# Re-ordering of the first-expert token selection against the placement steps in the pipelined tail of the mixer output loop

A Trainium2 kernel in Tile, reviewed for correctness before it was run.

## The reference

~~~python
import math
import jax
import jax.numpy as jnp
from jax import lax
import numpy as np
D_MODEL = 1024
BATCH = 1
SEQ = 512
DEPTH = 2
GRID_W = 64
CTX_LEN = 256
N_MIXERS = 3
N_HEADS = 16
N_KV_HEADS = 4
HEAD_DIM = 64
Q_PER_KV = N_HEADS // N_KV_HEADS
WINDOW = 128
ATTN_BLOCK = 128
ATTN_SCALE = HEAD_DIM ** -0.5
ROPE_BASE = 10000.0
ROPE_FREQS = HEAD_DIM // 4
CHUNK = 128
GMLP_WIDTH = D_MODEL
GMLP_GROUPS = 8
GMLP_GROUP_DIM = GMLP_WIDTH // GMLP_GROUPS
CONV_WIDTH = 3
N_EXPERTS = 16
N_EXPERT_GROUPS = 4
EXPERTS_PER_GROUP = N_EXPERTS // N_EXPERT_GROUPS
TOP_K = 2
D_EXPERT = 512
MOE_BLOCK = 128
ALPHA = (2 * DEPTH) ** 0.25
BETA = (8 * DEPTH) ** -0.25
LN_EPS = 1e-5
kernel_name = "hybrid_dit_interleaved_moe"
def layer_norm(x, g, b):
    xf = x.astype(jnp.float32)
    mu = jnp.mean(xf, axis=-1, keepdims=True)
    var = jnp.mean(jnp.square(xf - mu), axis=-1, keepdims=True)
    y = (xf - mu) * lax.rsqrt(var + LN_EPS) * g.astype(jnp.float32) + b.astype(jnp.float32)
    return y.astype(x.dtype)
def modulate(h, shift, scale):
    return h * (1 + scale) + shift
def axial_rope_tables(L, dtype):
    rows = L // GRID_W
    row = jnp.repeat(jnp.arange(rows), GRID_W).astype(jnp.float32)
    col = jnp.tile(jnp.arange(GRID_W), rows).astype(jnp.float32)
    freqs = jnp.power(ROPE_BASE, -jnp.arange(ROPE_FREQS, dtype=jnp.float32) / ROPE_FREQS)
    ar = row[:, None] * freqs[None, :]
    ac = col[:, None] * freqs[None, :]
    ang = jnp.concatenate([ar, ar, ac, ac], axis=-1)
    return jnp.cos(ang).astype(dtype), jnp.sin(ang).astype(dtype)
def apply_axial_rope(x, cos, sin):
    L = x.shape[1]
    bshape = (1, L) + (1,) * (x.ndim - 3) + (HEAD_DIM,)
    xr = x.reshape(x.shape[:-1] + (2, 2, ROPE_FREQS))
    rot = jnp.stack([-xr[..., 1, :], xr[..., 0, :]], axis=-2).reshape(x.shape)
    return x * cos.reshape(bshape) + rot * sin.reshape(bshape)
def qkv_project(h, w_qkv, with_q):
    B, L, _ = h.shape
    qd = N_HEADS * HEAD_DIM
    kd = N_KV_HEADS * HEAD_DIM
    if with_q:
        y = h @ w_qkv
        q = y[..., :qd].reshape(B, L, N_KV_HEADS, Q_PER_KV, HEAD_DIM)
        kv = y[..., qd:]
    else:
        q = None
        kv = h @ w_qkv[:, qd:]
    k = kv[..., :kd].reshape(B, L, N_KV_HEADS, HEAD_DIM)
    v = kv[..., kd:].reshape(B, L, N_KV_HEADS, HEAD_DIM)
    return q, k, v
def windowed_attention(q, k, v, kc, vc, sink):
    B, L = q.shape[:2]
    nb = L // ATTN_BLOCK
    n_loc = 3 * ATTN_BLOCK
    n_ctx = kc.shape[1]
    pad = ((0, 0), (ATTN_BLOCK, ATTN_BLOCK), (0, 0), (0, 0))
    kp = jnp.pad(k, pad)
    vp = jnp.pad(v, pad)
    qb = jnp.moveaxis(q.reshape(B, nb, ATTN_BLOCK, N_KV_HEADS, Q_PER_KV, HEAD_DIM), 1, 0)
    sink_col = jnp.broadcast_to(sink[None, :, :, None, None], (B, N_KV_HEADS, Q_PER_KV, ATTN_BLOCK, 1))
    offs_q = jnp.arange(ATTN_BLOCK)
    offs_k = jnp.arange(n_loc)
    def block(args):
        qblk, n = args
        kblk = lax.dynamic_slice_in_dim(kp, n * ATTN_BLOCK, n_loc, axis=1)
        vblk = lax.dynamic_slice_in_dim(vp, n * ATTN_BLOCK, n_loc, axis=1)
        qpos = n * ATTN_BLOCK + offs_q
        kpos = (n - 1) * ATTN_BLOCK + offs_k
        valid = ((jnp.abs(kpos[None, :] - qpos[:, None]) <= WINDOW)
                 & (kpos >= 0)[None, :] & (kpos < L)[None, :])
        s_loc = jnp.einsum("bqkgd,bskd->bkgqs", qblk, kblk, preferred_element_type=jnp.float32) * ATTN_SCALE
        s_loc = jnp.where(valid, s_loc, -jnp.inf)
        s_ctx = jnp.einsum("bqkgd,bckd->bkgqc", qblk, kc, preferred_element_type=jnp.float32) * ATTN_SCALE
        p = jax.nn.softmax(jnp.concatenate([s_loc, s_ctx, sink_col], axis=-1), axis=-1).astype(v.dtype)
        o = (jnp.einsum("bkgqs,bskd->bqkgd", p[..., :n_loc], vblk)
             + jnp.einsum("bkgqc,bckd->bqkgd", p[..., n_loc:n_loc + n_ctx], vc))
        return o
    out = lax.map(block, (qb, jnp.arange(nb)))
    return jnp.moveaxis(out, 0, 1).reshape(B, L, N_HEADS * HEAD_DIM)
def context_attention(qc, kc, vc, sink):
    B, C = qc.shape[:2]
    s = jnp.einsum("bqkgd,bckd->bkgqc", qc, kc, preferred_element_type=jnp.float32) * ATTN_SCALE
    sink_col = jnp.broadcast_to(sink[None, :, :, None, None], (B, N_KV_HEADS, Q_PER_KV, C, 1))
    p = jax.nn.softmax(jnp.concatenate([s, sink_col], axis=-1), axis=-1).astype(vc.dtype)
    o = jnp.einsum("bkgqc,bckd->bqkgd", p[..., :C], vc)
    return o.reshape(B, C, N_HEADS * HEAD_DIM)
def attention_mixer(hc, hl, w_qkv, w_o, sink, cos, sin, want_ctx):
    ql, kl, vl = qkv_project(hl, w_qkv, True)
    ql = apply_axial_rope(ql, cos, sin)
    kl = apply_axial_rope(kl, cos, sin)
    qc, kc, vc = qkv_project(hc, w_qkv, want_ctx)
    sink_f = sink.astype(jnp.float32).reshape(N_KV_HEADS, Q_PER_KV)
    yl = windowed_attention(ql, kl, vl, kc, vc, sink_f) @ w_o
    yc = context_attention(qc, kc, vc, sink_f) @ w_o if want_ctx else None
    return yc, yl
def chunk_gmlp(h, w_in, b_in, ln_g, ln_b, w_s, b_s, w_out):
    B, L, _ = h.shape
    n = L // CHUNK
    z = jax.nn.gelu(h @ w_in + b_in)
    u, v = z[..., :GMLP_WIDTH], z[..., GMLP_WIDTH:]
    v = layer_norm(v, ln_g, ln_b).reshape(B, n, CHUNK, GMLP_GROUPS, GMLP_GROUP_DIM)
    s = jnp.einsum("gpq,bnqgc->bnpgc", w_s, v) + b_s[None, None, :, :, None]
    return (u * s.reshape(B, L, GMLP_WIDTH)) @ w_out
def short_gated_conv(h, w_in, w_conv, w_out):
    D = h.shape[-1]
    proj = h @ w_in
    gb, gc, z = proj[..., :D], proj[..., D:2 * D], proj[..., 2 * D:]
    z = gc * z
    zp = jnp.pad(z, ((0, 0), (1, 1), (0, 0)))
    zc = w_conv[0] * zp[:, :-2] + w_conv[1] * zp[:, 1:-1] + w_conv[2] * zp[:, 2:]
    return (gb * zc) @ w_out
def routed_moe(h, router_w, router_bias, w1, w3, w2):
    T, D = h.shape
    s = jax.nn.sigmoid(jnp.dot(h, router_w, preferred_element_type=jnp.float32))
    s_sel = s + router_bias.astype(jnp.float32)
    grp_score = lax.top_k(s_sel.reshape(T, N_EXPERT_GROUPS, EXPERTS_PER_GROUP), TOP_K)[0].sum(-1)
    g = jnp.argmax(grp_score, axis=-1)
    in_group = (jnp.arange(N_EXPERTS) // EXPERTS_PER_GROUP)[None, :] == g[:, None]
    _, idx = lax.top_k(jnp.where(in_group, s_sel, -jnp.inf), TOP_K)
    sc = jnp.take_along_axis(s, idx, axis=-1)
    gate = sc / jnp.sum(sc, axis=-1, keepdims=True)
    N = T * TOP_K
    e_flat = idx.reshape(N).astype(jnp.int32)
    tok = jnp.repeat(jnp.arange(T, dtype=jnp.int32), TOP_K)
    counts = jnp.bincount(e_flat, length=N_EXPERTS)
    padded = (counts + MOE_BLOCK - 1) // MOE_BLOCK * MOE_BLOCK
    pad_end = jnp.cumsum(padded)
    pad_start = pad_end - padded
    start = jnp.cumsum(counts) - counts
    order = jnp.argsort(e_flat, stable=True)
    e_sorted = e_flat[order]
    dest = pad_start[e_sorted] + jnp.arange(N, dtype=jnp.int32) - start[e_sorted]
    n_blocks = -(-N // MOE_BLOCK) + N_EXPERTS
    P = n_blocks * MOE_BLOCK
    row_tok = jnp.full((P,), T, jnp.int32).at[dest].set(tok[order])
    row_gate = jnp.zeros((P,), jnp.float32).at[dest].set(gate.reshape(N)[order])
    blk_expert = jnp.minimum(
        jnp.searchsorted(pad_end, jnp.arange(n_blocks, dtype=jnp.int32) * MOE_BLOCK, side="right"),
        N_EXPERTS - 1)
    h_pad = jnp.concatenate([h, jnp.zeros((1, D), h.dtype)], axis=0)
    xs = h_pad[row_tok].reshape(n_blocks, MOE_BLOCK, D)
    def expert_block(args):
        xb, e = args
        return (jax.nn.silu(xb @ w1[e]) * (xb @ w3[e])) @ w2[e]
    ys = lax.map(expert_block, (xs, blk_expert)).reshape(P, D)
    out = jax.ops.segment_sum(ys * row_gate[:, None].astype(ys.dtype), row_tok, num_segments=T + 1)
    return out[:T]
def setup_inputs(seed: int = 0) -> dict:
    key = jax.random.key(seed)
    keys = jax.random.split(key, 32)
    kgen = (keys[i] for i in range(32))
    D = D_MODEL
    def nrm(shape, scale):
        return jax.random.normal(next(kgen), shape, jnp.float32) * scale
    n_a = len(range(0, DEPTH, N_MIXERS))
    n_b = len(range(1, DEPTH, N_MIXERS))
    n_c = len(range(2, DEPTH, N_MIXERS))
    qkv_width = (N_HEADS + 2 * N_KV_HEADS) * HEAD_DIM
    return {
        "x": nrm((BATCH, SEQ, D), 1.0),
        "c": nrm((BATCH, D), 1.0),
        "ctx": nrm((BATCH, CTX_LEN, D), 1.0),
        "c_ctx": nrm((D,), 1.0),
        "w_mod": nrm((DEPTH, D, 6 * D), 0.5 * D ** -0.5),
        "b_mod": nrm((DEPTH, 6 * D), 0.02),
        "ln1_g": 1.0 + nrm((DEPTH, D), 0.02),
        "ln1_b": nrm((DEPTH, D), 0.02),
        "ln2_g": 1.0 + nrm((DEPTH, D), 0.02),
        "ln2_b": nrm((DEPTH, D), 0.02),
        "router_w": nrm((D, N_EXPERTS), D ** -0.5),
        "router_bias": nrm((N_EXPERTS,), 0.01),
        "moe_w1": nrm((DEPTH, N_EXPERTS, D, D_EXPERT), D ** -0.5),
        "moe_w3": nrm((DEPTH, N_EXPERTS, D, D_EXPERT), D ** -0.5),
        "moe_w2": nrm((DEPTH, N_EXPERTS, D_EXPERT, D), BETA * D_EXPERT ** -0.5),
        "a_w_qkv": nrm((n_a, D, qkv_width), D ** -0.5),
        "a_w_o": nrm((n_a, N_HEADS * HEAD_DIM, D), BETA * (N_HEADS * HEAD_DIM) ** -0.5),
        "a_sink": nrm((n_a, N_HEADS), 0.5),
        "b_w_in": nrm((n_b, D, 2 * GMLP_WIDTH), D ** -0.5),
        "b_b_in": nrm((n_b, 2 * GMLP_WIDTH), 0.02),
        "b_ln_g": 1.0 + nrm((n_b, GMLP_WIDTH), 0.02),
        "b_ln_b": nrm((n_b, GMLP_WIDTH), 0.02),
        "b_w_s": nrm((n_b, GMLP_GROUPS, CHUNK, CHUNK), 0.5 * CHUNK ** -0.5),
        "b_b_s": 1.0 + nrm((n_b, CHUNK, GMLP_GROUPS), 0.02),
        "b_w_out": nrm((n_b, GMLP_WIDTH, D), BETA * GMLP_WIDTH ** -0.5),
        "c_w_in": nrm((n_c, D, 3 * D), D ** -0.5),
        "c_w_conv": nrm((n_c, CONV_WIDTH, D), CONV_WIDTH ** -0.5),
        "c_w_out": nrm((n_c, D, D), BETA * D ** -0.5),
    }
def reference(x, c, ctx, c_ctx, w_mod, b_mod, ln1_g, ln1_b, ln2_g, ln2_b,
              router_w, router_bias, moe_w1, moe_w3, moe_w2,
              a_w_qkv, a_w_o, a_sink,
              b_w_in, b_b_in, b_ln_g, b_ln_b, b_w_s, b_b_s, b_w_out,
              c_w_in, c_w_conv, c_w_out):
    B, L, D = x.shape
    C = ctx.shape[1]
    cos, sin = axial_rope_tables(L, x.dtype)
    silu_c = jax.nn.silu(c)
    silu_cc = jax.nn.silu(c_ctx)
    for i in range(DEPTH):
        kind, j = i % N_MIXERS, i // N_MIXERS
        want_ctx = i < DEPTH - 1
        mod_l = (silu_c @ w_mod[i] + b_mod[i])[:, None, :]
        mod_c = (silu_cc @ w_mod[i] + b_mod[i])[None, None, :]
        sh_a, sc_a, g_a, sh_f, sc_f, g_f = jnp.split(mod_l, 6, axis=-1)
        csh_a, csc_a, cg_a, csh_f, csc_f, cg_f = jnp.split(mod_c, 6, axis=-1)
        hl = modulate(x, sh_a, sc_a)
        hc = modulate(ctx, csh_a, csc_a)
        if kind == 0:
            yc, yl = attention_mixer(hc, hl, a_w_qkv[j], a_w_o[j], a_sink[j], cos, sin, want_ctx)
        elif kind == 1:
            gm = (b_w_in[j], b_b_in[j], b_ln_g[j], b_ln_b[j], b_w_s[j], b_b_s[j], b_w_out[j])
            yl = chunk_gmlp(hl, *gm)
            yc = chunk_gmlp(hc, *gm) if want_ctx else None
        else:
            sc_w = (c_w_in[j], c_w_conv[j], c_w_out[j])
            yl = short_gated_conv(hl, *sc_w)
            yc = short_gated_conv(hc, *sc_w) if want_ctx else None
        x = layer_norm(ALPHA * x + g_a * yl, ln1_g[i], ln1_b[i])
        if want_ctx:
            ctx = layer_norm(ALPHA * ctx + cg_a * yc, ln1_g[i], ln1_b[i])
        hl = modulate(x, sh_f, sc_f)
        if want_ctx:
            hc = modulate(ctx, csh_f, csc_f)
            tokens = jnp.concatenate([hc.reshape(-1, D), hl.reshape(-1, D)], axis=0)
        else:
            tokens = hl.reshape(-1, D)
        y = routed_moe(tokens, router_w, router_bias, moe_w1[i], moe_w3[i], moe_w2[i])
        x = layer_norm(ALPHA * x + g_f * y[-B * L:].reshape(B, L, D), ln2_g[i], ln2_b[i])
        if want_ctx:
            ctx = layer_norm(ALPHA * ctx + cg_f * y[:B * C].reshape(B, C, D), ln2_g[i], ln2_b[i])
    return x
_drawn_inputs = setup_inputs
def setup_inputs(seed=0):
    import zlib
    import numpy as np
    out = dict(_drawn_inputs(seed))
    spreads = {}
    factors = {'ctx': 5.907,
     'b_mod': 3.123,
     'a_sink': 64.0,
     'b_b_in': 8.0,
     'b_ln_g': 64.0,
     'b_ln_b': 64.0,
     'b_b_s': 38.935,
     'router_bias': 2.708}
    for name, (base, spread) in spreads.items():
        noise = np.random.default_rng([zlib.crc32(name.encode()), seed]).standard_normal(out[name].shape)
        drawn = base * np.exp(spread * noise) if base else spread * noise
        out[name] = jnp.asarray(drawn.astype(out[name].dtype))
    for name, factor in factors.items():
        out[name] = (out[name] * factor).astype(out[name].dtype)
    return out
~~~

## The kernel before

This version read memory that it had not written, or went out of bounds:

~~~text
RuntimeError: Attempt to read data for sbuf tensor oh0_729_3281 (id: 532) accessed memory that's potentially conflicting with
  - zt_682_3027 (line 93, id: 493)
~~~

Parts that the change does not touch are left out, as marked.

~~~python
import math
from contextlib import ExitStack, contextmanager
import concourse.bass as bass
import concourse.tile as tile
from concourse import mybir
from concourse._compat import with_exitstack
F32 = mybir.dt.float32
F32R = mybir.dt.float32r
BF = mybir.dt.bfloat16
I32 = mybir.dt.int32
AF = mybir.ActivationFunctionType
OP = mybir.AluOpType
AX = mybir.AxisListType
ALPHA = 4.0 ** 0.25
EPS = 1e-5
D = 1024
T = 512
NT = 4
E = 16
NB, NX = 23, 14
NEG = -1.0e30
OOB = 16384.0
MD = 2
PRE = 4
MLS, MLR = 6, 12
NS, NP, NU = 28, 12, 8
C_ID, C_COS, C_SIN, C_T16, C_PAIR, C_MISC, C_IOTA, C_KEEP = 0, 128, 384, 640, 896, 912, 944, 1072
C_MP, C_MN, C_TRI, C_SEL, C_SELX, C_END = 1072, 1200, 1328, 1456, 1584, 1712
def make_consts():
# ... lines 30 to 41 left out
    sgn = np.tile(np.concatenate([-np.ones(16), np.ones(16)]), 2)[None, :]
# ... lines 43 to 58 left out
def hybrid_kernel(ctx: ExitStack, tc: tile.TileContext, A, out, dbg=None, stop=None):
    nc = tc.nc
    dbg = dbg or {}
    V, SC, PE, GP, SP = nc.vector, nc.scalar, nc.tensor, nc.gpsimd, nc.sync
    cst = ctx.enter_context(tc.tile_pool(name="cst", bufs=1))
    S = ctx.enter_context(tc.tile_pool(name="s", bufs=NS))
    XP = ctx.enter_context(tc.tile_pool(name="xp", bufs=6))
    sm = ctx.enter_context(tc.tile_pool(name="sm", bufs=1))
    ps = ctx.enter_context(tc.tile_pool(name="ps", bufs=2, space=bass.MemoryType.PSUM))
    dr = ctx.enter_context(tc.tile_pool(name="dr", bufs=1, space=bass.MemoryType.DRAM))
# ... lines 69 to 73 left out
    def slot(shape, dt=F32, nm="s"):
        return S.tile(shape, dt, name=f"{nm}{nid()}", tag="s")
    def xslot(shape, dt=F32, nm="x"):
        return XP.tile(shape, dt, name=f"{nm}{nid()}", tag="x")
    def pslot():
        return PP[0].tile([128, 640], F32, name=f"P{nid()}", tag="P")
    def hslot(shape, dt=F32, nm="h"):
        return PP[0].tile(shape, dt, name=f"{nm}{nid()}", tag="h")
    def uslot(shape, dt=F32, nm="u"):
        return PP[0].tile(shape, dt, name=f"{nm}{nid()}", tag="u")
    def psA():
        return ps.tile([128, 1024], F32, name=f"pa{nid()}", tag="A", bufs=2)
    def psB():
        return ps.tile([128, 512], F32, name=f"pb{nid()}", tag="B", bufs=2)
    def psT(dt=F32):
        return ps.tile([128, 512], dt, name=f"pt{nid()}", tag="T", bufs=2)
    def small(shape, dt=F32, nm="m", bufs=2):
        return sm.tile(shape, dt, name=f"{nm}_{nid()}", tag=nm, bufs=bufs)
    def tt2(shape, dt=F32, nm="t"):
        return sm.tile(shape, dt, name=f"{nm}_{nid()}", tag="t2", bufs=9)
# ... lines 94 to 118 left out
    KSPLIT = ("qkv", "wo", "moe", "winv", "winu", "wout")
    raws, pairs, wdma = {}, {}, [None]
    issued, nsplit = [0], [0]
    LS, LR = [4], [8]
# ... lines 123 to 150 left out
    def fetch(l, c, j):
        R = RT[l]
# ... lines 153 to 198 left out
    zero = cst.tile([128, 128], F32, name="zero")
    GP.memset(zero, 0.0)
    cc = cst.tile([128, C_KEEP], F32, name="cc")
# ... lines 202 to 204 left out
    cvec = cst.tile([128, 16], F32, name="cvec")
    SC.dma_start(cvec, A["cvec"])
    bcol = cst.tile([128, 2, 48], F32, name="bcol")
    SC.dma_start(bcol, A["bcol"])
    sinkv = cst.tile([128, 16], F32, name="sinkv")
    SC.dma_start(sinkv, A["sink"].to_broadcast([128, 16]))
    rb = cst.tile([128, 16], F32, name="rb")
    SC.dma_start(rb, A["rbias"].to_broadcast([128, 16]))
    rw = cst.tile([128, 8, 16], F32, name="rw")
    SC.dma_start(rw, A["rw"])
    binu = cst.tile([128, 8], F32, name="binu")
    SC.dma_start(binu, A["binu"])
    binv, g2, b2 = [], [], []
    gcol = cst.tile([128, 16], F32, name="gcol")
    SC.dma_start(gcol, A["gcol"])
    lncol = cst.tile([128, 2, 4, 8], F32, name="lncol")
    SC.dma_start(lncol, A["lncol"])
    onesf = cst.tile([128, 128], F32, name="onesf")
    GP.memset(onesf, 1.0)
    idf = cc[:, C_ID:C_ID + 128]
    cs = cst.tile([128, 8, 32], F32, name="cs")
    SC.activation(cs[:, :, 0:16], cvec[:, 0:8, None].to_broadcast([128, 8, 16]), AF.Silu)
    SC.activation(cs[:, :, 16:32], cvec[:, 8:16, None].to_broadcast([128, 8, 16]), AF.Silu)
    sel2 = cst.tile([128, 2], F32R, name="sel2")
    V.tensor_copy(sel2[:, 0:1], ct[:, C_SEL - C_KEEP:C_SEL - C_KEEP + 1])
    V.tensor_copy(sel2[:, 1:2], ct[:, C_SELX - C_KEEP:C_SELX - C_KEEP + 1])
    idr = cst.tile([128, 128], F32R, name="idr")
    V.tensor_copy(idr, idf)
    idb = cst.tile([128, 128], BF, name="idb")
    V.tensor_copy(idb, idf)
    mk = cst.tile([128, 2, 128], BF, name="mk")
    V.tensor_copy(mk.rearrange("p a b -> p (a b)"), ct[:, C_MP - C_KEEP:C_MP - C_KEEP + 256])
    iotab = cst.tile([128, 128], BF, name="iotab")
    V.tensor_copy(iotab, cc[:, C_IOTA:C_IOTA + 128])
    trib = cst.tile([128, 128], BF, name="trib")
    V.tensor_copy(trib, ct[:, C_TRI - C_KEEP:C_TRI - C_KEEP + 128])
    onesb = cst.tile([128, 128], BF, name="onesb")
    V.memset(onesb, 1.0)
    selr = cst.tile([128, 128], F32R, name="selr")
    V.tensor_copy(selr, ct[:, C_SEL - C_KEEP:C_SEL - C_KEEP + 128])
    nsink = cst.tile([128, 16], F32, name="nsink")
    V.tensor_scalar(nsink, sinkv, -1.0, None, op0=OP.mult)
    aux = cst.tile([128, 4, 4], BF, name="aux")
# ... lines 248 to 251 left out
    mdr = dr.tile([8, D], F32, name="mdr")
    hdr = dr.tile([T, D], F32, name="hdr")
    ydr = dr.tile([NB * 128, D], F32, name="ydr")
    mcol = cst.tile([128, 16, 2], F32, name="mcol")
    mv = [cst.tile([128, 48], F32, name=f"mv{l}") for l in range(2)]
# ... lines 257 to 324 left out
    PP = [att.enter_context(tc.tile_pool(name="ph", bufs=8))]
# ... lines 326 to 441 left out
    OT = {}
    LR[0] = 6
    def att_unit(t, p, prev):
# ... lines 445 to 448 left out
        P = {}
# ... lines 450 to 478 left out
    def att_pv(t, p, P, kbs, es):
# ... lines 480 to 486 left out
        for i, kb in enumerate(kbs):
            tl = slot([128, 2, 512], F32, "PT")
            for a in range(2):
# ... lines 490 to 493 left out
                if a == 0:
                    yield
            def mm(i=i, kb=kb, tl=tl):
                for a in range(2):
                    g = 2 * p + a
                    PE.matmul(po[a * 64:(a + 1) * 64, :], Vt[kb // 3][:, kb % 3, g * 64:(g + 1) * 64], tl[:, a, :],
                              start=(i == 0), stop=(i == nb - 1), skip_group_check=True)
            if late:
                late.pop()()
            late.append(mm)
            yield
        late.pop()()
# ... lines 506 to 516 left out
    PP[0] = att.enter_context(tc.tile_pool(name="pp", bufs=NP))
# ... lines 518 to 529 left out
    PP[0] = ctx.enter_context(tc.tile_pool(name="pu", bufs=NU))
# ... lines 531 to 566 left out
    def in_order(*engines):
# ... lines 568 to 571 left out
        for i in traced[n:]:
            for e in engines:
                if i.engine == e.engine:
                    if e in before:
                        tc.add_manual_dep(i, before[e].name, mybir.DependencyInfo(
                            mybir.DependencyClass.NoSync, mybir.DependencyReason.DATA), reason="order")
                    before[e] = i
    RT = {}
    def ln1_rows(l):
        ga = load_row(mdr[l * 4:l * 4 + 1, :], alloc=uslot)
        G = load_row(mdr[l * 4 + 2:l * 4 + 3, :], alloc=uslot)
        B = load_row(mdr[l * 4 + 1:l * 4 + 2, :], alloc=uslot)
# ... lines 584 to 604 left out
        R = {}
# ... lines 606 to 644 left out
    def experts_of(l, s, t):
        R = RT[l]
# ... lines 647 to 678 left out
    def count(l, t):
        R = RT[l]
# ... lines 681 to 687 left out
    def places(l, t):
        R = RT[l]
# ... lines 690 to 696 left out
    def plan(l):
        R = RT[l]
        ND = NB - 1
# ... lines 700 to 721 left out
        L = tt2([128, ND, 15], F32, "pL")
# ... lines 723 to 736 left out
        def rows():
# ... lines 738 to 743 left out
            Q = small([128, 4, 16], F32, "pQ", 1)
# ... lines 745 to 789 left out
    def slots(l, i0, i1, eng=V):
        R = RT[l]
# ... lines 792 to 829 left out
    def pick(l, t, x):
        R = RT[l]
# ... lines 832 to 836 left out
    def first_xT(l):
        R = RT[l]
# ... lines 839 to 867 left out
        for k in range(4):
            PE.transpose(pt[:, k * 128:(k + 1) * 128], s[:, k * 128:(k + 1) * 128], idf)
        hh = tt2([128, 512], F32R, "hh")
        hlo = tt2([128, 512], F32R, "hl")
        SC.copy(hh, pt)
        V.tensor_sub(hlo, pt, hh.bitcast(F32))
        return hh, hlo
    def store(l, i, py, gf, ys=None):
        ys = ys or uslot([128, D], F32, "ys")
        for n in range(2):
            ns = slice(n * 512, n * 512 + 512)
            if i >= NB - 2:
                last_dve[0] = V.tensor_mul(ys[:, ns], py[n], gf[:, ns])
            else:
                SC.copy(ys[:, ns], py[n])
        if i >= NB - 2:
            SP.dma_start(ydr[i * 128:(i + 1) * 128, :], ys)
        else:
            GP.tensor_mul(ys, ys, gf)
            GP.dma_start(ydr[i * 128:(i + 1) * 128, :], ys)
    def collect(l, a, lim=NB * 128):
        R = RT[l]
        for t in range(4):
            GP.indirect_dma_start(out=R["y"][t, a], out_offset=None, in_=ydr[:lim],
                                  in_offset=bass.IndirectOffsetOnAxis(ap=R["row"][:, a, t:t + 1], axis=0),
                                  bounds_check=lim - 1, oob_is_err=False)
    def combine(l, X):
        R = RT[l]
        for t in range(4):
            R["y"][t, 0] = slot([128, D], F32, "y")
        collect(l, 0)
        for t in range(4):
            with tc.issue_after(last_dve[0].ins):
                V.scalar_tensor_tensor(X[t], R["y"][t, 1], R["g"][:, 1, t:t + 1], X[t], op0=OP.mult, op1=OP.add)
        for a in (0,):
            for t in range(4):
                V.scalar_tensor_tensor(X[t], R["y"][t, a], R["g"][:, a, t:t + 1], X[t], op0=OP.mult, op1=OP.add)
    def gemm2(ht, get, adv):
        py = [psB(), psB()]
        for k in range(4):
            w = get(8 + k)
            for a, b in ((0, 0), (0, 1), (1, 0)):
                for n in range(2):
                    PE.matmul(py[n], ht[a][:, k * 128:(k + 1) * 128], w[b][:, n * 512:n * 512 + 512],
                              start=(k == 0 and a + b == 0), stop=(k == 3 and a == 1))
            adv(8 + k)
        return py
    def moe(l, rest):
        R = RT[l]
        gf = load_row(mdr[l * 4 + 3:l * 4 + 4, :], alloc=xslot)
        xt = first_xT(l)
        slots(l, 1, 2)
        pend = None
        LS[0], LR[0] = 2, MLR
        def fin():
            i, ht = pend
            py = gemm2(ht, lambda j: hl("moe", l, i, j), lambda j: adv("moe", l, i, j))
            store(l, i if i < NX else i + NB - E, py, gf)
        for i in range(E):
            last_two = i >= NX
            if i == NX:
                xg = gather(R["gi"][:, NB:NB + 1], xo)
            elif i + 1 < NX:
                xg = gather(R["gi"][:, col(i + 1) + 2:col(i + 1) + 3])
                if i < 2:
                    with tc.issue_after(last[0].ins):
                        rest(2 * i, 2 * i + 2)
            if i == NX - 1:
                xo = xslot([128, D], F32, "xo")
                gather(R["gi"][:, NX:NX + 1], xo)
                R["n"] = nc.values_load(R["int"][0:1, 2 * (NB - 1):], min_val=1, max_val=NB,
                                        skip_runtime_bounds_check_because=why)
            if i == 0:
                rows, gates = plan(l)
            with ExitStack() as order:
                if i == 0:
                    order.enter_context(tc.issue_after(R["fV"].ins))
                    order.enter_context(tc.issue_after(R["fA"].ins))
                p = gemm1(xt, lambda j: hl("moe", l, i, j), lambda j: adv("moe", l, i, j))
            s = glu(p)
            if i + 1 < E:
                xt = to_xT(xg if i + 1 != NX else xo)
            if i == 0:
                rows()
                slots(l, 2, 5)
                LS[0], LR[0] = MLS, MLR
            if i == 10:
                gates()
            if i in (1, 5, 9):
                slots(l, (5, 9, 16)[i // 4], (9, 16, 24)[i // 4])
            if pend:
                fin()
            pend = (i, to_hT(s))
            if i >= NX - 1:
                fin()
                pend = None
            if i == NX - 1:
                more(l, gf, xo, xt)
            if i == NX:
                R["y"] = {(t, 1): slot([128, D], F32, "y") for t in range(4)}
                collect(l, 1, (NB - 1) * 128)
        limit[0] = len(pieces)
        if l == 0:
            issue(pos["winv", 3] + 1)
            binv.append(load_row(A["binv"], alloc=uslot))
        else:
            g2.append(load_row(A["ln2_g"][1:2, :]))
            b2.append(load_row(A["ln2_b"][1:2, :]))
    def more(l, gf, xo, xt):
        R = RT[l]
        n = R["n"]
        ys = slot([128, D], F32, "ys")
        pre = [(slot([128, 1024], F32R, "wh"), slot([128, 1024], F32R, "wl")) for _ in range(3)]
        w = {}
        issue(pos["moe", l, NX, 11] + 1)
        def part(i, j):
            hi, lo = w[i, j] = pre[j % 3]
            SC.copy(hi, ring[l, j])
            V.tensor_sub(lo, ring[l, j], hi.bitcast(F32))
        def block(i):
            gather(R["gi"][:, i + 1:i + 2], xo)
            p = psA()
            for j in range(2):
                fetch(l, i - 1, j)
            for k in range(8):
                part(i, k + 2)
                fetch(l, i - 1, k + 2)
                for a, b in ((0, 0), (0, 1), (1, 0)):
                    for h in range(2):
                        hs = slice(h * 512, h * 512 + 512)
                        PE.matmul(p[:, hs], xt[a][:, k, :], w[i, k][b][:, hs], start=(k == 0 and a + b == 0),
                                  stop=(k == 7 and a == 1))
            s = glu(p)
            ht = to_hT(s)
            to_xT(xo, xt)
            def ahead(j):
                part(i + (j + 2) // 12, (j + 2) % 12)
                if j < 10:
                    fetch(l, i - 1, j + 2)
            py = gemm2(ht, lambda j: w[i, j], ahead)
            store(l, i, py, gf, ys)
        part(NX, 0)
        part(NX, 1)
        with tc.If(n > E):
            block(NX)
            for i in range(NX + 1, NB - 2):
                with tc.If(n > i + 2):
                    block(i)
        for j in range(2):
            pairs["moe", l, NX, j] = w[NX, j]
        nsplit[0] = pos["moe", l, NX, 1] + 1
    def mix_out(l, name, X, lh):
        ga, g1, b1, G, B = ln1_rows(l)
        for j in range(8):
            hl(name, j)
        LS[0], LR[0] = 0, 8
        s = small([128, 4, 16], F32, "rs", 1)
        lg = psB()[:, 0:64]
        st = small([128, 4, 2, 6], F32, "ast", 1)
        R = RT[l]
        def to_h(t):
            h = uslot([128, D], F32, "h")
            GP.tensor_mul(h, X[t], G)
            GP.tensor_add(h, h, B)
            SC.dma_start(hdr[t * 128:(t + 1) * 128, :], h)
        def done(*steps):
            steps = list(steps)
            r = None
            while steps:
                for g in list(steps):
                    try:
                        v = next(g)
                        r = v if v else r
                    except StopIteration:
                        steps.remove(g)
            return r
        for t in range(4):
            p = psA()[:, 0:512]
            done(out_mm(name, 0, lh, t, p))
            residual(p, X[t], 0, ga, st[:, t, 0, :])
            done(logits(l, 0, t, X[t], lg))
        adv(name, 3)
        for j in range(PRE):
            hl("moe", l, 0, j)
        R["s"] = s
        none = lambda: iter(())
        with in_order(PE, V, SC):
            for t in range(6):
                a, b = t - 1, t - 2
                if 0 <= a < 4:
                    residual(p, X[a], 1, ga, st[:, a, 1, :])
                    lt = logits(l, 1, a, X[a], lg)
                else:
                    lt = none()
                if 0 < b < 4 and t < 5:
                    count(l, b - 1)
                if t < 4:
                    p = psA()[:, 0:512]
                    mm = out_mm(name, 1, lh, t, p)
                elif t == 4:
                    mm = (pick(l, i, X[i]) for i in range(2))
                else:
                    mm = none()
                next(mm, None)
                next(lt, None)
                next(mm, None)
                r = done(rstd_steps(st[:, a], "a") if 0 <= a < 4 else none(),
                         places(l, b - 1) if 0 < b and t < 5 else none(),
                         experts_of(l, s[:, b, :], b) if b >= 0 else none())
                done(lt)
                if 0 <= a < 4:
                    rstd, nmr = r
                    u = small([128, 16], F32, "ru")
                    V.scalar_tensor_tensor(u, R["se"], nmr, R["be"], op0=OP.mult, op1=OP.add)
                    V.scalar_tensor_tensor(u, lg[:, a * 16:(a + 1) * 16], rstd, u, op0=OP.mult, op1=OP.add)
                    SC.activation(s[:, a, :], u, AF.Sigmoid)
                    R["fA"] = SC.activation(X[a], X[a], AF.Identity, bias=nmr, scale=rstd)
                    to_h(a)
                done(mm)
                if t == 4:
                    count(l, 2)
                    done(places(l, 2))
                    pick(l, 2, X[2])
            count(l, 3)
            done(places(l, 3))
            pick(l, 3, X[3])
        adv(name, 7)
        def rest(t0, t1):
            for t in range(t0, t1):
                GP.tensor_mul(X[t], X[t], g1)
                GP.tensor_add(X[t], X[t], b1)
                dump(f"x{2 * l + 1}_{t}", X[t])
        return rest
    X0 = [xslot([128, D], F32, "x") for _ in range(4)]
    for t in range(4):
        SC.dma_start(X0[t], A["x"][t])
    rest = mix_out(0, "wo", X0, lambda t, c, s: OT[t, c // 4][:, s, (c % 4) * 128:(c % 4 + 1) * 128])
    if stop == "mix0": return
    moe(0, rest)
    X = X0
    lg2 = load_row(A["ln2_g"][0:1, :], alloc=uslot)
    lb2 = load_row(A["ln2_b"][0:1, :], alloc=uslot)
    for j in range(4):
        hl("winv", j)
    gc = small([128, 8], F32, "gc2", 1)
    bc = small([128, 8], F32, "bc2", 1)
    V.tensor_mul(gc, mv[1][:, 8:16], lncol[:, 0, 2, :])
    V.tensor_mul(bc, mv[1][:, 8:16], lncol[:, 0, 3, :])
    V.tensor_add(bc, bc, mv[1][:, 0:8])
    gT = [(slot([128, 2, 512], F32R, "gh"), slot([128, 2, 512], F32R, "gl")) for _ in range(4)]
    gk = {k: (gT[k // 2][0][:, k % 2, :], gT[k // 2][1][:, k % 2, :]) for k in range(8)}
    vv = [slot([128, D], F32, "v") for t in range(4)]
    def pre(t):
        x = X[t]
        rstd, nmr = ln_stats(x, "b")
        SC.activation(x, x, AF.Identity, bias=nmr, scale=rstd)
        ts = slice(t * 128, (t + 1) * 128)
        for a in range(2):
            pt = psT()
            for k in range(4):
                c = (a * 4 + k) * 128
                PE.transpose(pt[:, k * 128:(k + 1) * 128], x[:, c:c + 128], idf)
            tmp = tt2([128, 512], F32, "ht")
            for k in range(4):
                kk = a * 4 + k
                V.tensor_scalar(tmp[:, k * 128:(k + 1) * 128], pt[:, k * 128:(k + 1) * 128], gc[:, kk:kk + 1],
                                bc[:, kk:kk + 1], op0=OP.mult, op1=OP.add)
            for b in range(2):
                hi, lo = gT[a * 2 + b]
                tv = tmp[:, b * 256:(b + 1) * 256].rearrange("p (k n) -> p k n", k=2)
                SC.copy(hi[:, :, ts], tv)
                V.tensor_sub(lo[:, :, ts], tv, hi[:, :, ts].bitcast(F32))
        GP.tensor_mul(x, x, lg2)
        GP.tensor_add(x, x, lb2)
        dump(f"x2_{t}", x)
    def vhalf(t, n):
        ns = slice(n * 512, n * 512 + 512)
        p = psB()
        proj(p, gk, t, "winv", n)
        v = vv[t][:, ns]
        V.tensor_add(v, p, binv[0][:, ns])
        SC.activation(v, v, AF.Gelu_apprx_tanh)
    def vnorm(t):
        v = vv[t]
        rstd, nmr = ln_stats(v, "c")
        SC.activation(v, v, AF.Identity, bias=nmr, scale=rstd)
    combine(0, X)
    for t in range(4):
        pre(t)
    for j in range(4, 8):
        hl("winv", j)
    for t in range(4):
        vhalf(t, 0)
    LS[0], LR[0] = 0, 4
    adv("winv", 7)
    for t in range(4):
        vhalf(t, 1)
        vnorm(t)
    if stop == "layer0": return
    bsr = load_row(A["bs"], alloc=uslot)
    wsr = raw("ws")
    p = psA()
    for n in range(2):
        PE.matmul(p[:, n * 512:n * 512 + 512], onesf, wsr[:, n * 512:n * 512 + 512], start=True, stop=True)
    bs = uslot([128, D], F32, "bs")
    for f in range(8):
        fs = slice(f * 128, f * 128 + 128)
        V.scalar_tensor_tensor(bs[:, fs], p[:, fs], gcol[:, 8 + f:9 + f], bsr[:, fs], op0=OP.mult, op1=OP.add)
    LS[0], LR[0] = 2, 4
    gated = []
    for f in range(8):
        wh, wl = hl("winu", f)
        p = psB()
        for k in range(8):
            ws = slice(k * 128, k * 128 + 128)
            PE.matmul(p, wh[:, ws], gk[k][0], start=(k == 0), stop=False)
            PE.matmul(p, wh[:, ws], gk[k][1], start=False, stop=False)
            PE.matmul(p, wl[:, ws], gk[k][0], start=False, stop=(k == 7))
        adv("winu", f)
        uT = tt2([128, 512], F32, "uT")
        SC.activation(uT, p, AF.Gelu_apprx_tanh, bias=binu[:, f:f + 1])
        p = psT()
        for t in range(4):
            PE.matmul(p[:, t * 128:(t + 1) * 128], vv[t][:, f * 128:(f + 1) * 128],
                      wsr[:, f * 128:(f + 1) * 128], start=(t == 0), stop=(t == 3), skip_group_check=True)
        tm = tt2([128, 512], F32, "sg")
        V.scalar_tensor_tensor(tm.rearrange("p (t n) -> p t n", t=4), p.rearrange("p (t n) -> p t n", t=4),
                               gcol[:, f:f + 1], bs[:, None, f * 128:(f + 1) * 128].to_broadcast([128, 4, 128]),
                               op0=OP.mult, op1=OP.add)
        V.tensor_mul(tm, tm, uT)
        gp = slot([128, 2, 512], F32R, "gp")
        SC.copy(gp[:, 0, :], tm)
        V.tensor_sub(gp[:, 1, :], tm, gp[:, 0, :].bitcast(F32))
        gated.append(gp)
    rest = mix_out(1, "wout", X, lambda t, c, s: gated[c][:, s, t * 128:(t + 1) * 128])
    if stop == "mix1": return
    moe(1, rest)
    combine(1, X)
    for t in range(4):
        x = X[t]
        rstd, nmr = ln_stats(x, "b")
        SC.activation(x, x, AF.Identity, bias=nmr, scale=rstd)
        eng = GP if t == 0 else V
        eng.tensor_mul(x, x, g2[0])
        eng.tensor_add(x, x, b2[0])
        SP.dma_start(out[0, t * 128:(t + 1) * 128, :], x)
def host_arrays(inputs):
    import numpy as np
    g = {k: np.asarray(v) for k, v in inputs.items() if not k.startswith("c_w_")}
    r = {}
    c = np.ascontiguousarray
    r["x"] = c(g["x"][0].reshape(4, 128, D))
    r["xT"] = c(g["x"][0].T.reshape(4, 2, 128, T).transpose(0, 2, 1, 3).reshape(4, 128, 1024))
    r["cT"] = c(g["ctx"][0].T.reshape(2, 4, 128, 256).transpose(0, 2, 1, 3).reshape(2, 128, 1024))
    r["cvec"] = c(np.concatenate([g["c"][0].reshape(8, 128).T, g["c_ctx"].reshape(8, 128).T], 1))
    w = g["w_mod"].reshape(2, 2, 4, 128, 24, 256).transpose(0, 4, 1, 3, 2, 5)
    r["mod"] = c(w.reshape(2, 48, 128, 1024)[:1, :16])
    r["mt"] = c(g["w_mod"].transpose(0, 2, 1).reshape(2, 48, 128, 1024))
    r["crow"] = c(g["c"])
    r["bcol"] = c(g["b_mod"].reshape(2, 48, 128).transpose(2, 0, 1))
    ln = np.stack([g["ln1_g"], g["ln1_b"], g["ln2_g"], g["ln2_b"]], 1)
    r["lncol"] = c(ln.reshape(2, 4, 8, 128).transpose(3, 0, 1, 2))
    for n in ("ln1_g", "ln1_b", "ln2_g", "ln2_b"):
        r[n] = c(g[n])
    r["rw"] = c(g["router_w"].reshape(8, 128, 16).transpose(1, 0, 2))
    r["rbias"] = c(g["router_bias"].reshape(1, 16))
    r["sink"] = c(g["a_sink"].reshape(1, 16))
    w = g["a_w_qkv"][0].reshape(4, 2, 128, 3, 512)[:, :, :, [2, 0, 1]]
    r["qkv"] = c(w.transpose(3, 0, 2, 1, 4).reshape(12, 128, 1024))
    w = g["a_w_o"][0].reshape(2, 2, 4, 64, 1024).transpose(0, 2, 1, 3, 4).reshape(4, 2, 128, 2, 512)
    r["wo"] = c(w.transpose(3, 0, 2, 1, 4).reshape(8, 128, 1024))
    moe = np.empty((2, E, 12, 128, 1024), np.float32)
    moe[:, :, :8, :, :512] = g["moe_w1"].reshape(2, E, 8, 128, 512)
    moe[:, :, :8, :, 512:] = g["moe_w3"].reshape(2, E, 8, 128, 512)
    moe[:, :, 8:] = g["moe_w2"].reshape(2, E, 4, 128, 1024)
    r["moe"] = moe
    w = g["b_w_in"][0].reshape(8, 128, 2048)
    r["winu"] = c(w[:, :, :1024].reshape(8, 128, 8, 128).transpose(2, 1, 0, 3).reshape(8, 128, 1024))
    r["winv"] = c(w[:, :, 1024:].reshape(4, 2, 128, 2, 512).transpose(3, 0, 2, 1, 4).reshape(8, 128, 1024))
    r["binu"] = c(g["b_b_in"][0, :1024].reshape(8, 128).T)
    r["binv"] = c(g["b_b_in"][:, 1024:])
    r["gcol"] = c(np.concatenate([g["b_ln_g"][0].reshape(8, 128).T, g["b_ln_b"][0].reshape(8, 128).T], 1))
    r["ws"] = c(g["b_w_s"][0].transpose(2, 0, 1).reshape(128, 1024))
    r["bs"] = c(g["b_b_s"][0].T.reshape(1, 1024))
    r["wout"] = c(g["b_w_out"][0].reshape(4, 2, 128, 2, 512).transpose(3, 0, 2, 1, 4).reshape(8, 128, 1024))
    r["consts"] = make_consts()
    return r
def kernel(**inputs):
    import concourse.bacc as _bacc
    from concourse.bass_utils import run_bass_kernel_spmd as _run
    nc = _bacc.Bacc("TRN2", target_bir_lowering=False, num_devices=1)
    arrays = host_arrays(inputs)
    A = {k: nc.dram_tensor("in_" + k, a.shape, mybir.dt.from_np(a.dtype), kind="ExternalInput").ap()
         for k, a in arrays.items()}
    out = nc.dram_tensor("out_x", (1, T, D), F32, kind="ExternalOutput").ap()
    with tile.TileContext(nc, schedule_with_timeline_sim=True) as tc:
        hybrid_kernel(tc, A, out)
    r = _run(nc, [{"in_" + k: a for k, a in arrays.items()}], core_ids=[0])
    return r.results[0]["out_x"]
~~~

## The change

In the software-pipelined second half of `mix_out`, the first expert's tokens are picked with matmuls while routing for later token tiles is still in progress. At trip `t == 4` the selection for token tile 0 stays early, filling the PE slot left once `out_mm` has no more work. The selection for tile 1 moves behind that trip's routing steps, next to the count, placement and selection of tile 2. The values computed and the accumulation order over token tiles stay the same.

~~~diff
--- before.py
+++ after.py
@@ -1064,9 +1064,9 @@
                 if t < 4:
                     p = psA()[:, 0:512]
                     mm = out_mm(name, 1, lh, t, p)
                 elif t == 4:
-                    mm = (pick(l, i, X[i]) for i in range(2))
+                    mm = (pick(l, i, X[i]) for i in range(1))
                 else:
                     mm = none()
                 next(mm, None)
                 next(lt, None)
@@ -1084,8 +1084,9 @@
                     R["fA"] = SC.activation(X[a], X[a], AF.Identity, bias=nmr, scale=rstd)
                     to_h(a)
                 done(mm)
                 if t == 4:
+                    pick(l, 1, X[1])
                     count(l, 2)
                     done(places(l, 2))
                     pick(l, 2, X[2])
             count(l, 3)
~~~

## The check

The check is the build for the chip, then a run in the instruction-level simulator with its race detector on. The run must end, and the outputs must be finite and agree with the reference within bounds. The ways it can end:

A. it passes
B. a data race: two accesses to the same memory (SBUF, PSUM or DRAM) that nothing orders, a PSUM bank conflict among them
C. a semaphore race: a wait that different increments can meet, or an increment or clear that is not ordered with a wait and can change what the wait sees
D. deadlock or hang: instructions wait on each other for ever, whether the build finds the cycle, the simulator stops, or the run times out
E. NaN or inf turns up in an output or on the way
F. wrong values: finite, but they differ from the reference by more than the check allows
G. a read of memory that was never written or still holds another tile's data, or an access out of bounds
H. the build refuses the kernel: no space, an operand or instruction that the hardware rules do not allow, or a check of the builder such as low-precision accumulation
I. the chip stops the program with an error

## The review, before the run

The earlier stop was a read of `oh0_729`, whose bytes still belonged to `zt_682`, a `t2` tile from line 93. The bodies of `pick`, `places` and `count` are not shown, so the call order must explain it.

**Trip trace, with `a = t - 1` and `b = t - 2`.**
- t=2: `experts_of` runs for tile 0.
- t=3: `count(l, b - 1)` is `count(l, 0)`. The first `done(...)` runs `places(l, 0)` and `experts_of` for tile 1 to exhaustion.
- t=4: `count(l, 1)` comes first, then `next(mm, None)`, `next(lt, None)`, `next(mm, None)`, and only then the `done(...)` holding `places(l, 1)` and `experts_of` for tile 2.
- t=5: `experts_of` for tile 3. After the loop come `count`, `places` and `pick` for tile 3.

With `range(2)`, the second `next(mm, None)` called `pick(l, 1, X[1])` before `places(l, 1)`. This fits one shared `oh0` tile with a slice per token tile. `places(l, 0)` has given it a slot and written slice 0, while slice 1 still holds the old `zt` bytes. A per-tile dictionary entry created in `places` would more likely have failed with a Python lookup error.

**After the change.**
- `pick(0)` follows `places(0)` by a whole trip.
- `pick(1)` sits after `done(mm)`, hence after `places(l, 1)` is exhausted.
- `pick(2)` follows `done(places(l, 2))`, and `pick(3)` follows `done(places(l, 3))`.

Every selection now has its placement traced before it. Tile therefore sees a write followed by a read and makes the semaphore.

**Generator mechanics.** `range(1)` yields once. The second `next(mm, None)` returns the default, and `done(mm)` catches `StopIteration` at once. No pick is lost or doubled: tiles 0, 1, 2 and 3 each appear once.

**X tiles.** `X[1]` is normalised by `SC.activation(X[a], X[a], AF.Identity, ...)` at t=2. `to_h` only reads it, and `rest` modifies it later, inside `moe`. `pick(1)` reads the same value as before.

**PSUM accumulation.** Picks still run in order 0, 1, 2, 3, so a start flag tied to tile 0 remains first. `in_order(PE, V, SC)` fixes PE order to the traced order. The Trainium skill's "PSUM — Partial Sum Buffer" says matmuls write PSUM in issue order. Logits matmuls now fall between picks 0 and 1, but `lg` is its own `psB` tile. Its bank cannot be the selection accumulator's while both are live, so a start flag there cannot clear the accumulator's bits.

**Slots.** No tile is added. `oh0` was already live until `pick(3)`, so the nine `t2` slots see no longer lifetime from it. A selection accumulator begun by `pick(0)` and read in `first_xT` also keeps its lifetime. If it is a `psA` tile, it needs the slot from t=2, whose reader `residual` was traced at t=3. The other slot's reader, at t=4, is traced before `pick(0)`.

**Deadlock.** `add_manual_dep` edges follow traced order, and the moved call adds only forward data edges. A cycle would need a slot whose release is traced after the write that needs it. The move can lengthen only a temporary made before `pick(1)` and last read by it. The shared one-hot and `X[1]` both outlive that point already.

**Count chain.** `count(l, 2)` still follows `experts_of` for tile 2 and `places(l, 1)`. The picks sit outside the count recurrence, and a pick does not appear to feed it.

**Races and build rules.** No operand, dtype, shape or engine changes. Tile derives the waits, and the manual edges are NoSync additions.

**Least trust.** The hidden body of `places` deserves it: slice `t` must be fully written there, not in some later step. Faults further on, in `moe` or layer 1, could also have been masked by the early stop. Nothing visible points to either, and tiles 2 and 3 use the same placement-then-pick sequence.

Chances: A 0.83, B 0.02, C 0.01, D 0.03, E 0.01, F 0.04, G 0.04, H 0.01, I 0.01.

Forecast: A.

## The result

The version passed the check.

## Why

The two versions differ only in where `pick(l, 1, X[1])` is traced. The earlier one stopped on a read of `oh0_729_3281`, and this one passes. The early call was therefore the cause, and the trip count shows what it ran ahead of.

**Selection against placement.** With `b = t - 2`, trip 3 runs `count(l, 0)` and then `places(l, 0)` inside the `r = done(...)` call. Trip 4 runs `count(l, 1)`, and `places(l, 1)` in the same call. The two `next(mm, None)` calls come before that call.
- Under `range(2)`, the first `next(mm, None)` traced the pick of tile 0, whose placement was a trip old. The second traced the pick of tile 1, before `places(l, 1)` had run.
- Under `range(1)`, the second call finds the generator finished and returns its default. The new line `pick(l, 1, X[1])` stands after `done(mm)`, so `places(l, 1)` is already exhausted.
- Tiles 2 and 3 already had this order: `done(places(l, 2))` then `pick(l, 2, X[2])`, and `done(places(l, 3))` then `pick(l, 3, X[3])`.

Tile derives its waits from traced order. A read traced before its write gets no wait for that write, and here the slot still held the previous tenant's bytes. The message names that tenant as `zt_682_3027` from line 93, which is the `tt2` line with `tag="t2", bufs=9`.

**Each tile picked once.** `range(1)` and the new line change together. These slips are not run:
- Keeping `range(2)` beside the new line would pick tile 1 twice and keep the early read.
- Shrinking the range without the new line would leave tile 1 out of the first expert's rows, which points to wrong values.
- Putting the new line above `r = done(...)` would restore the early read.

**Engine order.** `with in_order(PE, V, SC)` chains each of these engines in traced order. The early pick was pinned ahead of later work on its own engine. With its read traced first, Tile also orders an overlapping placement write behind that read, so the scheduler could not mend the order by moving the pick back, with or without `in_order`. The new chain has only forward edges, and the run ended, so no slot cycle arose.

**PSUM across the longer gap.** More of trip 4 now falls between picks 0 and 1, including the remaining steps of `lt` and the placement and expert work in `done(...)`. Logits write `lg = psB()[:, 0:64]`, a tile of its own. The picks keep the order 0, 1, 2, 3, so an accumulation opened by tile 0 still opens first. The agreeing outputs support this, although the flags in `pick` are not printed.

**`X[1]`.** It is normalised at trip 2, where `a = 1`. After that `to_h` only reads it, until `rest` runs inside `moe`. The delayed pick sees the same values.

**What the evidence does not settle.** The bodies of `places` and `pick` are left out. One `oh0` tile with a slice per token tile, slice 0 already written, fits the message, but another layout filled by `places` could fit too. No run isolates the PSUM or slot arguments; the pass shows only that they did no visible harm here.

## On a chip

The expert choice rests on `SC.activation(s[:, a, :], u, AF.Sigmoid)`, and the Trainium skill's "ScalarE: Activation LUTs" says that the engine evaluates tables fitted to an error budget, 40 ULP for sigmoid. A token whose expert scores nearly tie could be routed differently on a chip. Nothing shown says how closely the simulator follows those tables, and no chip run is shown.

## The review in hindsight

The review was right, and the deciding step was the trip count at t=4: `next(mm, None)` twice, and "only then the `done(...)` holding `places(l, 1)`". That placed the earlier failing read before its write, and it showed that `range(1)` with the later call repairs tile 1 while tiles 2 and 3 already had the safe order. Counting each pick once closed the other likely slip, a doubled or lost tile.

The slot and PSUM paragraphs argued conditionally about hidden bodies, for instance "If it is a `psA` tile". Those were marked as such, but "`oh0` was already live until `pick(3)`" was stated flatly although it rests on the shared-tile reading, which the printed code does not settle. Neither did harm here. One thing it could have added is that Tile orders a write behind an overlapping read traced before it, which is why the earlier version could not be rescued by scheduling.

## What to carry to other kernels

In a software-pipelined loop built from generators, list for each trip which `next` and which draining call traces each producer and each consumer. A consumer traced ahead of its producer gets no wait for that producer's write, and the earlier run here was stopped at a read of another tile's bytes for that reason. When a call is moved out of a generator, check that the range shrinks by exactly the calls that moved and that the moved call stands after the drain that finishes its producer.
